# The first eight modulation (ada) slabs all go through plain fp32 matmuls; the hi/lo split counters and the slab prefetch are renumbered

A Trainium2 kernel in raw Bass, reviewed for correctness before it was run.

## The reference

~~~python
import jax, jax.numpy as jnp
from jax import lax
import numpy as np
D_MODEL = 1024
BATCH = 1
SEQ = 512
DEPTH = 1
DEC_BATCH = 8
DEC_SEQ = 1
PAST_LEN = 4096
PAGE_SIZE = 128
D_CONV = D_MODEL
CONV_K = 31
GLA_HEADS = 4
GLA_DK = D_MODEL // 2
GLA_DV = D_MODEL
GLA_HK = GLA_DK // GLA_HEADS
GLA_HV = GLA_DV // GLA_HEADS
GLA_RANK = 16
GLA_TAU = 16.0
GLA_CHUNK = 64
D_FF = ((8 * D_MODEL // 3 + 255) // 256) * 256
N_ADA = 9
EPS = 1e-6
IN_SPLITS = (D_CONV, D_CONV, GLA_DK, GLA_DK, GLA_DV, GLA_DV, GLA_RANK, D_MODEL, D_MODEL)
N_IN = sum(IN_SPLITS)
kernel_name = 'hybrid_conformer_gla_decoder_step'
def rms_norm(x, g):
    xf = x.astype(jnp.float32)
    y = xf * lax.rsqrt(jnp.mean(xf * xf, axis=-1, keepdims=True) + EPS)
    return (y * g.astype(jnp.float32)).astype(x.dtype)
def layer_norm(x, g, b):
    xf = x.astype(jnp.float32)
    mu = jnp.mean(xf, axis=-1, keepdims=True)
    var = jnp.mean(jnp.square(xf - mu), axis=-1, keepdims=True)
    y = (xf - mu) * lax.rsqrt(var + EPS) * g.astype(jnp.float32) + b.astype(jnp.float32)
    return y.astype(x.dtype)
def modulate(h, shift, scale):
    return h * (1 + scale[:, None, :]) + shift[:, None, :]
def swiglu(h, w_gate, w_up, w_down):
    return (jax.nn.silu(h @ w_gate) * (h @ w_up)) @ w_down
def causal_depthwise_conv(u, buf, w, b):
    upad = jnp.concatenate([buf.astype(u.dtype), u], axis=1)
    y = lax.conv_general_dilated(upad, w[:, None, :].astype(u.dtype), window_strides=(1,), padding='VALID',
                                 dimension_numbers=('NWC', 'WIO', 'NWC'), feature_group_count=u.shape[-1])
    return y + b, upad[:, -(CONV_K - 1):]
def gla_chunked(q, k, v, log_a, s0):
    bsz, t_len, n_h, _ = q.shape
    blk = min(GLA_CHUNK, t_len)
    n_c = -(-t_len // blk)
    pad = n_c * blk - t_len
    def prep(a):
        a = jnp.pad(a.astype(jnp.float32), ((0, 0), (0, pad), (0, 0), (0, 0)))
        return a.reshape(bsz, n_c, blk, n_h, a.shape[-1]).transpose(1, 0, 3, 2, 4)
    mask = jnp.tril(jnp.ones((blk, blk), dtype=bool))
    def step(s, inp):
        qc, kc, vc, lac = inp
        bc = jnp.cumsum(lac, axis=2)
        o_inter = jnp.einsum('bhtk,bhkv->bhtv', qc * jnp.exp(bc), s)
        diff = bc[:, :, :, None, :] - bc[:, :, None, :, :]
        decay = jnp.exp(jnp.where(mask[:, :, None], diff, -jnp.inf))
        scores = jnp.einsum('bhtk,bhsk,bhtsk->bhts', qc, kc, decay)
        o_intra = jnp.einsum('bhts,bhsv->bhtv', scores, vc)
        b_last = bc[:, :, -1:, :]
        s_new = jnp.exp(b_last[:, :, 0, :, None]) * s + jnp.einsum('bhsk,bhsv->bhkv', kc * jnp.exp(b_last - bc), vc)
        return s_new, o_inter + o_intra
    s_fin, o = lax.scan(step, s0.astype(jnp.float32), (prep(q), prep(k), prep(v), prep(log_a)))
    o = o.transpose(1, 0, 3, 2, 4).reshape(bsz, n_c * blk, n_h, v.shape[-1])[:, :t_len]
    return o, s_fin
def decoder(x, c, conv_state, gla_state, w_ada, b_ada, norm_ffn1, ffn1_gate, ffn1_up, ffn1_down,
            norm_mix, w_in, conv_w, conv_b, conv_ln_g, conv_ln_b, w_conv_out, w_alpha, b_alpha,
            gla_norm, w_gla_out, w_out, norm_ffn2, ffn2_gate, ffn2_up, ffn2_down,
            norm_final, w_ada_final, b_ada_final):
    bsz, t_len, _ = x.shape
    c_act = jax.nn.silu(c)
    split_idx = np.cumsum(IN_SPLITS)[:-1]
    new_conv, new_gla = [], []
    for i in range(DEPTH):
        mod = c_act @ w_ada[i] + b_ada[i]
        sh1, sc1, gt1, sh2, sc2, gt2, sh3, sc3, gt3 = jnp.split(mod, N_ADA, axis=-1)
        h = modulate(rms_norm(x, norm_ffn1[i]), sh1, sc1)
        x = x + 0.5 * gt1[:, None, :] * swiglu(h, ffn1_gate[i], ffn1_up[i], ffn1_down[i])
        h = modulate(rms_norm(x, norm_mix[i]), sh2, sc2)
        z = h @ w_in[i]
        ca, cb, q, k, v, r, a_lr, g_conv, g_gla = jnp.split(z, split_idx, axis=-1)
        u = ca * jax.nn.sigmoid(cb)
        d, conv_new = causal_depthwise_conv(u, conv_state[i], conv_w[i], conv_b[i])
        y_conv = jax.nn.silu(layer_norm(d, conv_ln_g[i], conv_ln_b[i])) @ w_conv_out[i]
        log_a = jax.nn.log_sigmoid((a_lr @ w_alpha[i] + b_alpha[i]).astype(jnp.float32)) / GLA_TAU
        qh = q.reshape(bsz, t_len, GLA_HEADS, GLA_HK) * (GLA_HK ** -0.5)
        kh = k.reshape(bsz, t_len, GLA_HEADS, GLA_HK)
        vh = v.reshape(bsz, t_len, GLA_HEADS, GLA_HV)
        lah = log_a.reshape(bsz, t_len, GLA_HEADS, GLA_HK)
        o, s_new = gla_chunked(qh, kh, vh, lah, gla_state[i])
        o = rms_norm(o, gla_norm[i].reshape(GLA_HEADS, GLA_HV)).reshape(bsz, t_len, GLA_DV).astype(x.dtype)
        y_gla = (o * jax.nn.silu(r)) @ w_gla_out[i]
        merged = jax.nn.sigmoid(g_conv) * y_conv + jax.nn.sigmoid(g_gla) * y_gla
        x = x + gt2[:, None, :] * (merged @ w_out[i])
        h = modulate(rms_norm(x, norm_ffn2[i]), sh3, sc3)
        x = x + 0.5 * gt3[:, None, :] * swiglu(h, ffn2_gate[i], ffn2_up[i], ffn2_down[i])
        new_conv.append(conv_new.astype(conv_state.dtype))
        new_gla.append(s_new.astype(gla_state.dtype))
    shf, scf = jnp.split(c_act @ w_ada_final + b_ada_final, 2, axis=-1)
    y = modulate(rms_norm(x, norm_final), shf, scf)
    return y, jnp.stack(new_conv), jnp.stack(new_gla)
def setup_inputs(seed: int = 0) -> dict:
    key = jax.random.key(seed)
    ks = jax.random.split(key, 40)
    def nrm(k, shape, scale):
        return jax.random.normal(k, shape, dtype=jnp.float32) * scale
    def gain(k, shape):
        return 1.0 + nrm(k, shape, 0.02)
    L = DEPTH
    return {
        'x_prompt': nrm(ks[0], (BATCH, SEQ, D_MODEL), 1.0),
        'x_sample': nrm(ks[1], (DEC_BATCH, DEC_SEQ, D_MODEL), 1.0),
        'c_prompt': nrm(ks[2], (BATCH, D_MODEL), 1.0),
        'c_sample': nrm(ks[3], (DEC_BATCH, D_MODEL), 1.0),
        'state_conv': nrm(ks[4], (L, DEC_BATCH, CONV_K - 1, D_CONV), 0.5),
        'state_gla': nrm(ks[5], (L, DEC_BATCH, GLA_HEADS, GLA_HK, GLA_HV), 0.5),
        'w_ada': nrm(ks[6], (L, D_MODEL, N_ADA * D_MODEL), 0.5 * D_MODEL ** -0.5),
        'b_ada': nrm(ks[7], (L, N_ADA * D_MODEL), 0.01),
        'norm_ffn1': gain(ks[8], (L, D_MODEL)),
        'ffn1_gate': nrm(ks[9], (L, D_MODEL, D_FF), D_MODEL ** -0.5),
        'ffn1_up': nrm(ks[10], (L, D_MODEL, D_FF), D_MODEL ** -0.5),
        'ffn1_down': nrm(ks[11], (L, D_FF, D_MODEL), D_FF ** -0.5),
        'norm_mix': gain(ks[12], (L, D_MODEL)),
        'w_in': nrm(ks[13], (L, D_MODEL, N_IN), D_MODEL ** -0.5),
        'conv_w': nrm(ks[14], (L, CONV_K, D_CONV), CONV_K ** -0.5),
        'conv_b': nrm(ks[15], (L, D_CONV), 0.02),
        'conv_ln_g': gain(ks[16], (L, D_CONV)),
        'conv_ln_b': nrm(ks[17], (L, D_CONV), 0.02),
        'w_conv_out': nrm(ks[18], (L, D_CONV, D_MODEL), D_CONV ** -0.5),
        'w_alpha': nrm(ks[19], (L, GLA_RANK, GLA_DK), GLA_RANK ** -0.5),
        'b_alpha': nrm(ks[20], (L, GLA_DK), 0.1),
        'gla_norm': gain(ks[21], (L, GLA_DV)),
        'w_gla_out': nrm(ks[22], (L, GLA_DV, D_MODEL), GLA_DV ** -0.5),
        'w_out': nrm(ks[23], (L, D_MODEL, D_MODEL), D_MODEL ** -0.5),
        'norm_ffn2': gain(ks[24], (L, D_MODEL)),
        'ffn2_gate': nrm(ks[25], (L, D_MODEL, D_FF), D_MODEL ** -0.5),
        'ffn2_up': nrm(ks[26], (L, D_MODEL, D_FF), D_MODEL ** -0.5),
        'ffn2_down': nrm(ks[27], (L, D_FF, D_MODEL), D_FF ** -0.5),
        'norm_final': gain(ks[28], (D_MODEL,)),
        'w_ada_final': nrm(ks[29], (D_MODEL, 2 * D_MODEL), 0.5 * D_MODEL ** -0.5),
        'b_ada_final': nrm(ks[30], (2 * D_MODEL,), 0.01),
    }
def reference(x_prompt, x_sample, c_prompt, c_sample, state_conv, state_gla,
              w_ada, b_ada, norm_ffn1, ffn1_gate, ffn1_up, ffn1_down,
              norm_mix, w_in, conv_w, conv_b, conv_ln_g, conv_ln_b, w_conv_out, w_alpha, b_alpha,
              gla_norm, w_gla_out, w_out, norm_ffn2, ffn2_gate, ffn2_up, ffn2_down,
              norm_final, w_ada_final, b_ada_final):
    weights = (w_ada, b_ada, norm_ffn1, ffn1_gate, ffn1_up, ffn1_down,
               norm_mix, w_in, conv_w, conv_b, conv_ln_g, conv_ln_b, w_conv_out, w_alpha, b_alpha,
               gla_norm, w_gla_out, w_out, norm_ffn2, ffn2_gate, ffn2_up, ffn2_down,
               norm_final, w_ada_final, b_ada_final)
    bp = x_prompt.shape[0]
    zero_conv = jnp.zeros((DEPTH, bp, CONV_K - 1, D_CONV), dtype=state_conv.dtype)
    zero_gla = jnp.zeros((DEPTH, bp, GLA_HEADS, GLA_HK, GLA_HV), dtype=state_gla.dtype)
    y_prompt, conv_p, gla_p = decoder(x_prompt, c_prompt, zero_conv, zero_gla, *weights)
    y_sample, conv_s, gla_s = decoder(x_sample, c_sample, state_conv, state_gla, *weights)
    return (y_prompt, y_sample, conv_p, gla_p, conv_s, gla_s)
_drawn_inputs = setup_inputs
def setup_inputs(seed=0):
    import zlib
    import numpy as np
    out = dict(_drawn_inputs(seed))
    spreads = {}
    factors = {'norm_ffn1': 8.0,
     'conv_b': 8.0,
     'conv_ln_g': 64.0,
     'conv_ln_b': 64.0,
     'gla_norm': 64.0,
     'norm_ffn2': 22.698,
     'norm_final': 7.582,
     'b_ada_final': 4.214}
    for name, (base, spread) in spreads.items():
        noise = np.random.default_rng([zlib.crc32(name.encode()), seed]).standard_normal(out[name].shape)
        drawn = base * np.exp(spread * noise) if base else spread * noise
        out[name] = __import__('jax').numpy.asarray(drawn.astype(out[name].dtype))
    for name, factor in factors.items():
        out[name] = (out[name] * factor).astype(out[name].dtype)
    return out
~~~

## The kernel before

This version passed the check below.

Parts that the change does not touch are left out, as marked.

~~~python
from contextlib import ExitStack
import numpy as np
import concourse.bass as bass
from concourse import mybir
F32 = mybir.dt.float32
F32R = mybir.dt.float32r
BF16 = mybir.dt.bfloat16
U16 = mybir.dt.uint16
ALU = mybir.AluOpType
ACT = mybir.ActivationFunctionType
AX_X = mybir.AxisListType.X
P = 128
D = 1024
KT = D // P
NP = 512
NS = 8
N = NP + NS
HALF = N // 2
FF = 2816
TAPS = 31
HEADS = 4
DK = 128
DV = 256
RANK = 16
CH = 128
NC = NP // CH
LEVELS = [64, 32, 16, 8, 4, 2, 1]
EPS = 1e-6
UP = TAPS - 1 + N
GROUPS = [8, 8, 6]
W_IN = {"ca": 0, "cb": 1024, "q": 2048, "k": 2560, "v": 3072, "r": 4096, "a": 5120,
        "gc": 5136, "gg": 6160}
VECS = ["norm_ffn1", "norm_mix", "norm_ffn2", "norm_final", "conv_b", "conv_ln_g", "conv_ln_b",
        "gla_norm", "b_alpha"]
VROW = {name: 8 * j for j, name in enumerate(VECS)}
NVEC = 8 * 8 + 4
TAPS_AT = [1, 2, 1, 1, 2, 0, 1, 2, 1, 2, 2, 0]
TAPS2_AT = [0, 0, 1, 1, 1, 2, 0, 0, 1, 1, 1, 0]
HIDDEN0 = 2
CONSTS = 30
CONSTS_START = 3
CONSTS_SMALL = 7
NADA = 88
(SH1, SC1, GT1, SH2, SC2, GT2, SH3, SC3, GT3, SHF, SCF) = range(11)
class Lin:
    def __init__(self, base, per=0, i=None):
        self.base, self.per, self.i = base, per, i
    def __add__(self, k):
        return Lin(self.base + k, self.per, self.i)
    def half(self):
        return Lin(self.base // 2, self.per // 2, self.i)
    def value(self, mul=1, add=0):
        v = self.base * mul + add
        return v if self.i is None else self.i * (self.per * mul) + v
class Chain:
# ... lines 56 to 67 left out
        self.eng.wait_ge(self.sem, self.n.value(add=-back))
    def link(self, ins):
        self.mark(ins)
        self.wait()
def bodies(eng, count, peel):
    if peel:
        yield None, 0
    with eng.Fori(0, count - peel) as i:
        yield i, peel
ADA0 = 8
ADA_SLABS = NADA // 2
FIRST = [4, 0, 5, 1, 6, 2, 7, 3]
SPLIT_AT = [2, 4, 5, 6]
ADA_UP = [ADA0, ADA0 + GROUPS[0] + 4, ADA0 + GROUPS[0] + GROUPS[1] + 8]
ADA_DOWN = [ADA_UP[g] + GROUPS[g] for g in range(3)]
def plan():
    at, n = {}, 0
    for name, units in ([(f"{w}1_{g}", u) for g in range(3) for w, u in (("up", GROUPS[g] * 2), ("down", 8))]
                        + [("conv", 16), ("alr", 4), ("qk", 8), ("v", 8), ("gates", 24),
                           ("yconv", 8), ("ygla", 8), ("out", 8)]
                        + [(f"{w}2_{g}", u) for g in range(3) for w, u in (("up", GROUPS[g] * 2), ("down", 8))]):
        at[name] = n
        n += units
    return at, n
def decoder_step(nc, a, o):
    at, UNITS = plan()
    A = {k: v for k, v in a.items()}
    with ExitStack() as ctx:
        def sb(name, shape, dt=F32):
            return ctx.enter_context(nc.sbuf_tensor(name, shape, dt))
        def overlay(*views):
            out = []
            for name, shape, dt in views[:-1]:
                with nc.sbuf_tensor(name, shape, dt) as t:
# ... lines 102 to 105 left out
        def sem(name):
            return ctx.enter_context(nc.semaphore(name))
# ... lines 108 to 113 left out
        BF = 2 * KT * N
# ... lines 115 to 122 left out
        with ExitStack() as c2:
            for nm in ("f_hi", "f_lo"):
                f_hl.append(c2.enter_context(nc.sbuf_tensor(nm, [P, KT, N], F32R)))
# ... lines 126 to 129 left out
        E_ = wk("E").rearrange("p (b n) -> p b n", b=2)
        M_ = wk("M").rearrange("p (b n) -> p b n", b=2)
        EB = wk("EB")
        QS = wk("QS")
        SC = wk("SC")
        KTK = wk("KTK").rearrange("p (c n) -> p c n", c=NC)
        VH = wk("VH").rearrange("p (c n) -> p c n", c=NC)
        SB = wk("SB").rearrange("p (c n) -> p c n", c=NC)
        ST = wk("ST").rearrange("p (b n) -> p b n", b=NS)
# ... lines 139 to 169 left out
        x_rows_d = nc.dram_tensor("x_rows_d", [NS, 4 * N], F32, kind="Internal").ap()
# ... lines 171 to 178 left out
        def ada_slot(m):
            slot = m.base % 2
            loads = (m + (-ADA0 - slot)).half() + (ADA0 + 5) // 6 + 1
            return raw_a[:, slot], s_araw[slot], loads.value(16)
        def first_slot(i):
            slot = i % 6
            return raw_a[:, slot] if slot < 2 else raw_w[:, slot - 2], s_araw[slot], 16 * (i // 6 + 1)
        pu = [ctx.enter_context(nc.psum_tensor(f"pu{p}", [P, 2, 512], F32)) for p in range(2)]
        pg = ctx.enter_context(nc.psum_tensor("pg", [P, 4, 512], F32))
        gates_d = nc.dram_tensor("gates_d", [3, KT, P, N], F32, kind="Internal").ap()
# ... lines 189 to 236 left out
        MIX = {"k": 1, "qs": 2, 7: 10} | {l: l + 3 for l in range(7)}
# ... lines 238 to 244 left out
        def _(sp):
            def cols(w, c, k=KT, r0=0):
                v = w[r0:r0 + k * P, :].rearrange("(k p) n -> p k n", p=P)
                return v[:, :, bass.ds(c if isinstance(c, int) else sp.snap(c), 256)]
            def load(n, slot, src, k=KT):
                if n.i is not None or n.base >= 4:
                    sp.wait_ge(s_lo, n.value(add=-2))
                    sp.sem_inc(s_free, 1)
                sp.dma_start(raw[:, slot, 0:k, :], src).then_inc(s_raw[slot], 16)
            def pair(n, w, c, c2=None, k=KT, r0=0):
                load(n, 0, cols(w, c, k, r0), k)
# ... lines 256 to 280 left out
                    pair(Lin(at[name], 4, i), A[w][0], i * 512)
            ffn(2)
            yp = o["y_prompt"][0].rearrange("(c p) d -> p c d", p=P)
            for a, b in ((0, 4), (4, 6), (6, 8)):
                sp.wait_ge(s_ye, b)
                sp.dma_start(yp[:, :, a * P:b * P], ytok[:, :, a * P:b * P]).then_inc(s_fin, 16)
            sp.wait_ge(s_yse, 1)
            sp.dma_start(o["y_sample"].rearrange("b t d -> (b t) d"), ysrow).then_inc(s_fin, 16)
            sp.wait_ge(s_fin, 64)
        @block.gpsimd
        def _(pool):
            def ada_load(m, w, c):
                pool.wait_ge(s_wal, m.value(add=-5))
                pool.sem_inc(s_afree, 1)
                dst, s_loaded, _ = ada_slot(m)
                v = w.rearrange("(k p) n -> p k n", p=P)
                pool.dma_start(dst, v[:, :, bass.ds(c, 256)]).then_inc(s_loaded, 16)
            def first_load(i):
                if i >= 6:
                    pool.wait_ge(s_ad, i - 5)
                dst, s_loaded, _ = first_slot(i)
                v = w_ada.rearrange("(k p) n -> p k n", p=P)
                pool.dma_start(dst, v[:, :, FIRST[i] * 256:FIRST[i] * 256 + 256]).then_inc(s_loaded, 16)
            nc.gpsimd.memset(ident[:], 0.0).then_inc(s_const, 1)
            nc.gpsimd.memset(ones[:], 1.0).then_inc(s_const, 1)
            pool.wait_ge(s_const, 1)
            nc.gpsimd.affine_select(out=ident[:], in_=ident[:], compare_op=ALU.not_equal, fill=1.0,
                                    base=0, pattern=[[-1, P]], channel_multiplier=1).then_inc(s_const, 1)
            first_load(0)
            nc.gpsimd.memset(sel[:], 0.0).then_inc(s_const, 1)
            for j in range(2):
                pool.wait_ge(s_const, CONSTS_START + 1 + j)
# ... lines 313 to 323 left out
                n += 1
                for base, step in ((0, 1), (h - 1, -1)):
                    pool.wait_ge(s_const, n)
                    nc.gpsimd.affine_select(out=v, in_=v, compare_op=ALU.is_ge, fill=0.0, base=base,
                                            pattern=[[-step * 2 * h, P // (2 * h)], [0, 2], [0, h]],
                                            channel_multiplier=step).then_inc(s_const, 1)
                    n += 1
            nc.gpsimd.affine_select(out=masks[:, 7, :], in_=masks[:, 7, :], compare_op=ALU.not_equal,
                                    fill=1.0, base=0, pattern=[[-1, P]], channel_multiplier=1
                                    ).then_inc(s_const, 1)
            assert n + 1 == CONSTS
            pool.wait_ge(s_ad, ADA0)
            with pool.Fori(0, (36 - ADA0) // 2) as i:
                for j in range(2):
                    ada_load(Lin(ADA0 + j, 2, i), w_ada, i * 512 + 256 * (ADA0 + j))
            with pool.Fori(0, 4) as i:
                for j in range(2):
                    ada_load(Lin(36 + j, 2, i), A["w_ada_final"], i * 512 + 256 * j)
            pool.dma_start(o["conv_s"][0, :, 0:TAPS - 2, :], A["state_conv"][0, :, 1:TAPS - 1, :]
                           ).then_inc(s_cpy, 16)
            pool.wait_ge(s_te, 5)
            pool.wait_ge(s_tp, 3 + KT)
            rows_st = A["state_conv"][0].rearrange("(g b) j f -> g (b j) f", g=2)
            for g in range(2):
                pool.dma_start(convs[0:120, g * D:(g + 1) * D], rows_st[g]).then_inc(s_ld["st"], 16)
            st_in = A["state_gla"][0].rearrange("b h k v -> h k b v")
            st_out = o["gla_s"][0].rearrange("b h k v -> h k b v")
            pool.wait_ge(s_done, at["conv"])
            pool.dma_start(walpha, A["w_alpha"][0]).then_inc(s_ld["wa"], 16)
            pool.dma_start(ST, st_in[0]).then_inc(s_st, 16)
            pool.wait_ge(s_x, 3 * KT)
# ... lines 355 to 382 left out
        def _(pe):
            mm = nc.tensor.matmul
            def weights_and_psum(n, p):
                pe.wait_ge(s_lo, n.value(add=1))
                if n.i is not None or n.base >= 2:
                    pe.wait_ge(s_evac[p], n.half().value())
            def unit(n, p, hi, lo, k_tiles=KT, ready=None, done=1):
                weights_and_psum(n, p)
# ... lines 391 to 407 left out
                    if k == 1 and between is not None:
                        between()
                    for p in range(2):
                        for j, (w, m) in enumerate(((w_hi, hi), (w_hi, lo), (w_lo, hi))):
                            for e in range(2):
                                last = mm(pu[p][:, e, 0:HALF], w[p][:, k, :], m[:, k, e * HALF:(e + 1) * HALF],
                                          start=(k == 0 and j == 0), stop=(k == KT - 1 and j == 2))
                        if k == KT - 1:
                            last.then_inc(s_done, 1)
            def ada(m):
                slot = m.base % 2
                pe.wait_ge(s_ar, m.value(add=-1))
                pe.wait_ge(s_wal, m.value(1, -3))
                for k in range(KT):
                    for j in range(2):
                        last = mm(pg[0:20, 2 + slot, 0:256], c_hl[:, k, :], wa[slot][:, j, k, :],
                                  start=(k == 0 and j == 0), stop=(k == KT - 1 and j == 1))
                last.then_inc(s_ad, 1)
            def ada_transpose(m):
                slot = m.base % 2
                if m.i is not None or m.base >= 2:
                    pe.wait_ge(s_mod, m.value(add=-1))
                pe.wait_ge(s_ar, m.value(1, 1))
                for e in range(2):
                    last = mm(pg[:, slot, 10 * e:10 * e + 10], rows_a[:, slot, e * P:(e + 1) * P], sel[:],
                              start=True, stop=True)
                last.then_inc(s_at, 1)
            def sums(src, ps=pg):
                for e in range(2):
                    last = mm(ps[:, e, 0:HALF], ones[:], src[:, e * HALF:(e + 1) * HALF],
                              start=True, stop=True)
                return last
            def norm_sums(q):
                pe.wait_ge(s_sqf, KT * (q + 1))
                sums(sg[:, 2, :]).then_inc(s_ss, 1)
            def first_ada(i):
                if i >= 2:
                    pe.wait_ge(s_ar, i - 1)
                rows_ps = pg[:, 2 + i % 2, 0:256]
                if i in SPLIT_AT:
                    j = SPLIT_AT.index(i)
                    pe.wait_ge(s_c, 2)
                    pe.wait_ge(s_wal, j + 1)
                    for k in range(KT):
                        for e in range(2):
                            last = mm(rows_ps[0:20], c_hl[:, k, :], wa[j % 2][:, e, k, :],
                                      start=(k == 0 and e == 0), stop=(k == KT - 1 and e == 1))
                else:
                    src, s_loaded, v = first_slot(i)
                    pe.wait_ge(s_te, 1)
                    pe.wait_ge(s_loaded, v)
                    for k in range(KT):
                        last = mm(rows_ps[0:10], c_f[:, k, :], src[:, k, :], start=(k == 0), stop=(k == KT - 1))
                last.then_inc(s_ad, 1)
            def first_transpose(i):
                slot = i % 2
                pe.wait_ge(s_ar, i + 1)
                if i >= 2:
                    pe.wait_ge(s_mod, i - 1)
                for e in range(2):
                    half = slice(e * P, (e + 1) * P)
                    if i in SPLIT_AT:
                        last = mm(pg[:, slot, 10 * e:10 * e + 10], rows_a[:, slot, half], sel[:], start=True, stop=True)
                    else:
                        last = nc.tensor.transpose(pg[:, slot, 10 * e:10 * e + 10], rows_a[0:10, slot, half],
                                                   ident[0:10, 0:10])
                last.then_inc(s_at, 1)
            pe.wait_ge(s_const, CONSTS_START)
            pe.wait_ge(s_ld["c"], 32)
            for t in range(KT):
                last = nc.tensor.transpose(pg[:, 0, 10 * t:10 * t + 9], crow[:, t * P:(t + 1) * P], ident[0:9, 0:9])
            last.then_inc(s_tp, 1)
            first_ada(0)
            pe.wait_ge(s_ld["x"], 64)
            for t in range(KT):
                if t >= 4:
                    pe.wait_ge(s_td if t % 2 else s_te, (2 + t // 2 - 2) if t % 2 == 0 else t // 2 - 1)
                for c in range(4):
                    last = nc.tensor.transpose(pu[t % 4 // 2][:, t % 2, c * P:(c + 1) * P],
                                               xtok[:, c, t * P:(t + 1) * P], ident[:])
                last.then_inc(s_tp, 1)
            pe.wait_ge(s_ld["xs"], 16)
            for t in range(KT):
                last = nc.tensor.transpose(pg[:, 0, NS * t:NS * t + NS], xsrow[:, t * P:(t + 1) * P], ident[0:NS, 0:NS])
            last.then_inc(s_tp, 1)
            pe.wait_ge(s_ld["vec"], 16 * len(VECS))
            pe.wait_ge(s_ld["b"], 32)
# ... lines 495 to 497 left out
            for g in range(2):
                last = nc.tensor.transpose(pg[:, 1, 160 + g * 124:160 + g * 124 + 124], cwrow[:, g, :],
                                           ident[0:124, 0:124])
            last.then_inc(s_tp, 1)
            first_ada(1)
            pe.wait_ge(s_const, CONSTS_SMALL)
            pe.wait_ge(s_td, 6)
            first_transpose(0)
            first_ada(2)
            first_transpose(1)
            pe.wait_ge(s_te, 5)
            pe.wait_ge(s_sqf, KT)
            sums(sg[:, 2, :], pu[1]).then_inc(s_ss, 1)
            for i in range(3, ADA0):
                first_ada(i)
                first_transpose(i - 1)
            def rest():
                first_transpose(ADA0 - 1)
                pe.wait_ge(s_const, CONSTS)
            def ffn(which):
                def ada_part(c, m, i):
                    if which == 1:
                        (ada_transpose if c % 2 else ada)(Lin(m + c // 2, 2, i))
                for g in range(3):
                    n0 = at[f"up{which}_{g}"]
                    for i, k in bodies(pe, GROUPS[g] // 2, g == 0):
                        if g == 0 and i is None:
                            unit_pair(Lin(n0), h_hi, h_lo, s_h, (which - 1) * 3 * KT, rest if which == 1 else None)
                        for c in range(4):
                            if g or i is not None or c >= 2:
                                unit(Lin(n0 + 4 * k + c, 4, i), c % 2, h_hi, h_lo)
                            ada_part(c, ADA_UP[g] + 2 * k, i)
# ... lines 530 to 574 left out
            def logits(h):
                b = 2 * (h % 2)
                if h == 0:
                    pe.wait_ge(s_evac[0], at["alr"] // 2 + 2)
                    pe.wait_ge(s_ld["wa"], 16)
                    pe.wait_ge(s_cts, 1)
                elif h >= 2:
# ... lines 582 to 595 left out
            def v_transposes(i, k, e):
                for p in range(2):
                    pe.wait_ge(s_evac[p], Lin(at["v"] + 4 * k + 2 * e, 4, i).half().value(add=1))
                if i is not None or e:
                    pe.wait_ge(s_v, Lin(2 * k + e, 2, i).value())
# ... lines 601 to 621 left out
            def k_transposes(h):
                pe.wait_ge(s_gm, h.value(10, MIX["k"]))
                for c in range(NC):
                    nc.tensor.transpose(pg[:, 2, c * CH:(c + 1) * CH], M_[:, 0, c * CH:(c + 1) * CH], ident[:])
                nc.tensor.transpose(pg[0:NS, 3, 0:DK], M_[:, 0, NP:N], ident[:]).then_inc(s_kt, 1)
            def chunk_states(h):
                pe.wait_ge(s_kr, h.value(2, 2))
# ... lines 629 to 729 left out
        def _(act):
            af = nc.scalar.activation
            chain = Chain(act, s_ac)
            def split_hi(n, p, slot):
                act.wait_ge(s_raw[slot], n.half().half().value(16, 16))
                nc.scalar.copy(w_hi[p][:], raw[:, slot, :, p * P:(p + 1) * P]).then_inc(s_hi, 1)
            def step(n, more=True):
                act.wait_ge(s_done, n.value(1, 1))
                if more:
                    c = n.base % 4
                    split_hi(n + 2, c % 2, ((c + 2) // 2) % 2)
            def ada_split(m):
                act.wait_ge(s_ad, m.value(add=-1))
                src, s_loaded, v = ada_slot(m)
                act.wait_ge(s_loaded, v)
                nc.scalar.copy(wa[m.base % 2][:, 0], src).then_inc(s_wah, 1)
            def first_split(j):
                i = SPLIT_AT[j]
                if j == 1:
                    act.wait_ge(s_tp, 3 + KT)
                if j >= 2:
                    act.wait_ge(s_ad, SPLIT_AT[j - 2] + 1)
                src, s_loaded, v = first_slot(i)
                act.wait_ge(s_loaded, v)
                nc.scalar.copy(wa[j % 2][:, 0], src).then_inc(s_wah, 1)
            def first_rows(i):
                slot = i % 2
                r = 20 if i in SPLIT_AT else 10
                if i >= 2:
                    act.wait_ge(s_at, i - 1)
                act.wait_ge(s_ad, i + 1)
                nc.scalar.copy(rows_a[0:r, slot], pg[0:r, 2 + slot, 0:256]).then_inc(s_ar, 1)
            def ada_rows(m):
                slot = m.base % 2
                if m.i is not None or m.base >= 2:
                    act.wait_ge(s_at, m.value(add=-1))
                act.wait_ge(s_ad, m.value(1, 1))
                nc.scalar.copy(rows_a[:, slot], pg[0:20, 2 + slot, 0:256]).then_inc(s_ar, 1)
            def psum(p):
                return pu[p][:, :, 0:HALF]
            def square(q, t, src, s=None, v=0):
                if t.i is not None or t.base >= 2:
                    act.wait_ge(s_sqf, t.value(add=KT * q - 1))
                if s is not None:
                    act.wait_ge(s, t.value(add=v + 1))
                af(sg[:, t.base % 2, :], tile(src, t.value()), ACT.Square).then_inc(s_sq, 1)
            def rstd(ss, ps=pg):
                act.wait_ge(s_ss, ss)
                chain.link(af(halves(sg[:, 3, :]), ps[:, 0:2, 0:HALF], ACT.Ln, scale=1 / D, bias=eps[:]))
                af(sg[:, 3, :], sg[:, 3, :], ACT.Exp, scale=-0.5).then_inc(s_root, 1)
            def modulate(j, sc, sh, tiles=range(KT)):
                for t in tiles:
# ... lines 782 to 785 left out
                    act.wait_ge(s_hf, KT * j + t + 1)
                    nc.scalar.copy(h_hi[:, t, 0:NP], full).then_inc(s_hh, 1)
            act.dma_start(crow[0:1, :], A["c_prompt"]).then_inc(s_ld["c"], 16)
            act.dma_start(crow[1:9, :], A["c_sample"]).then_inc(s_ld["c"], 16)
# ... lines 790 to 800 left out
            cwr = A["conv_w"][0].rearrange("j (t n) -> (j t) n", n=P)
            for g in range(2):
                act.dma_start(cwrow[:, g, :], cwr[g * 124:(g + 1) * 124, :]).then_inc(s_ld["cw"], 16)
            act.wait_ge(s_cf, 1)
            act.wait_ge(s_tp, 1)
            af(c_f[:, :, 0:9], pg[:, 0, 0:80].rearrange("p (t n) -> p t n", n=10)[:, :, 0:9], ACT.Silu
               ).then_inc(s_te, 1)
            act.wait_ge(s_te, 1)
            nc.scalar.copy(c_hl[:, :, 0:10], c_f[:]).then_inc(s_c, 1)
            for t in range(0, KT, 2):
                act.wait_ge(s_tp, 2 + t)
                nc.scalar.copy(x[:, t, 0:NP], pu[t % 4 // 2][:, 0, :]).then_inc(s_te, 1)
            first_split(0)
            first_rows(0)
            act.wait_ge(s_te, 5)
            act.wait_ge(s_td, 5)
            for t in range(0, 4):
                square(0, Lin(t), x)
            first_rows(1)
            for t in range(4, KT):
                square(0, Lin(t), x)
            first_split(1)
            first_rows(2)
            rstd(1, pu[1])
            first_rows(3)
            first_split(2)
            first_rows(4)
            first_split(3)
            first_rows(5)
            modulate(0, SC1, SH1, range(0, 2))
            first_rows(6)
            split_hi(Lin(0), 0, 0)
            split_hi(Lin(1), 1, 0)
            modulate(0, SC1, SH1, range(2, 4))
            first_rows(7)
            modulate(0, SC1, SH1, range(4, KT))
            for m in range(ADA0, ADA0 + 2):
                ada_split(Lin(m))
            def ffn(which):
                def ada_part(c, m, i):
# ... lines 841 to 843 left out
                for g in range(3):
                    n0 = at[f"up{which}_{g}"]
                    a0 = (which - 1) * (FF // P) + sum(GROUPS[:g])
                    for i, k0 in bodies(act, GROUPS[g] // 2, n0 == 0):
                        for c in range(4):
# ... lines 849 to 854 left out
                            else:
                                act.wait_ge(s_evac[c % 2], n.half().value(1, 1))
                                nc.scalar.copy(tile(f_hi, Lin(2 * k0 + c - 2, 2, i).value()), sg[:, c - 2, :]
                                               ).then_inc(s_ahi, 1)
# ... lines 859 to 875 left out
            def conv_units(i, n0, per):
                for c in range(4):
                    n = Lin(n0 + c, per, i)
                    step(n)
                    if c < 2:
                        if i is not None:
                            act.wait_ge(s_evac[c], n.half().value())
                        af(halves(sg[:, c, :]), psum(c), ACT.Sigmoid).then_inc(s_evac[c], 1)
                    elif i is None:
# ... lines 885 to 894 left out
            for e in (1, 0):
                nc.scalar.copy(alr[:, e * HALF:(e + 1) * HALF], pu[0][0:RANK, e, 0:HALF]).then_inc(s_evac[e], 2)
            for c in range(2):
                act.wait_ge(s_raw[1], Lin(n).half().half().value(16, 16))
                act.sem_inc(s_hi, 1)
            for c in range(2, 4):
# ... lines 901 to 916 left out
            for i, k in bodies(act, 2, 1):
                for c in range(4):
                    step(Lin(at["qk"] + 4 * k + c, 4, i))
                    af(halves(tile(qk, Lin(2 * c + k, 1, i).value())), psum(c % 2), ACT.Copy,
                       scale=DK ** -0.5 if i is None else 1.0).then_inc(s_evac[c % 2], 1)
                    if i is None:
                        if c == 0:
# ... lines 924 to 935 left out
            with act.Fori(0, 2) as i:
                for c in range(4):
                    step(Lin(at["v"] + c, 4, i))
                    nc.scalar.copy(halves(sg[:, c, :]), psum(c % 2)).then_inc(s_evac[c % 2], 1)
                    if c >= 2:
                        e = c - 2
# ... lines 942 to 960 left out
            with act.Fori(0, 2) as i:
                for hh in range(2):
                    h = Lin(hh, 2, i)
                    for s in range(6):
                        gate(i, 6 * hh + s)
                        if s == 0:
                            af(EB, tile(lb, h.value()), ACT.Exp, scale=1 / 16).then_inc(s_ge, 1)
                            act.wait_ge(s_gd, h.value(8, 1))
                            af(E_[:, 0, :], E_[:, 0, :], ACT.Exp, scale=1 / 16).then_inc(s_ge, 1)
                            nc.scalar.copy(VH, vtok[:, :, bass.ds(h.value(DV), DV)]).then_inc(s_gk, 1)
                            exp(h, 0)
                            exp(h, 1)
                        if s == 1:
                            act.wait_ge(s_kt, h.value(1, 1))
                            nc.scalar.copy(KTK, pg[:, 2, :].rearrange("p (c n) -> p c n", c=NC)).then_inc(s_kr, 1)
                            nc.scalar.copy(ks8[:], pg[0:NS, 3, 0:DK]).then_inc(s_kr, 1)
                            exp(h, 2)
                            exp(h, 3)
# ... lines 979 to 983 left out
                        if s == 5:
# ... lines 985 to 988 left out
                            act.wait_ge(s_o, h.value(2, 2))
                            nc.scalar.copy(dst[:, :, 0:NP], pg[:, 2:4, :]).then_inc(s_oe, 1)
                for j in range(4):
                    act.wait_ge(s_gsp[j], i * 48 + 48)
# ... lines 993 to 998 left out
            for t in range(KT):
# ... lines 1000 to 1002 left out
                act.wait_ge(s_hf, 2 * KT + t + 1)
                nc.scalar.copy(h_hi[:, t, :], d[:, t, :]).then_inc(s_hh, 1)
            def o_roots(h):
                for j in (h, h + 1):
# ... lines 1007 to 1012 left out
            for i, k in bodies(act, 2, 1):
# ... lines 1014 to 1017 left out
                for c in range(4):
# ... lines 1019 to 1023 left out
                    act.wait_ge(s_of, t.value(add=1))
                    nc.scalar.copy(tile(o_hi, t.value()), tile(qk, t.value())).then_inc(s_oh, 1)
            with act.Fori(0, 2) as i:
                for c in range(4):
                    step(Lin(at["ygla"] + c, 4, i))
                    act.wait_ge(s_mf, i * 4 + (c + 1))
                    nc.scalar.copy(tile(h_hi, i * 4 + c), sg[:, c % 2, :]).then_inc(s_mh, 1)
            for i, k in bodies(act, 2, 1):
                for c in range(4):
# ... lines 1033 to 1042 left out
            act.wait_ge(s_yt, 1)
            nc.scalar.copy(ysrow.rearrange("p (e n) -> p e n", e=2), pu[0][0:NS, :, :]).then_inc(s_yse, 1)
        @block.vector
        def _(dve):
            V = nc.vector
            chain = Chain(dve, s_dv)
            conv = Chain(dve, s_cv)
            def split_lo(n, p, slot):
                dve.wait_ge(s_raw[slot], n.half().half().value(16, 16))
                dve.wait_ge(s_hi, n.value(1, 1))
                V.tensor_tensor(w_lo[p][:], raw[:, slot, :, p * P:(p + 1) * P], w_hi[p][:].bitcast(F32),
                                ALU.subtract).then_inc(s_lo, 1)
            def step(n, more=True):
                dve.wait_ge(s_done, n.value(1, 1))
                if more:
                    c = n.base % 4
                    split_lo(n + 2, c % 2, ((c + 2) // 2) % 2)
            def psum(p):
                return pu[p][:, :, 0:HALF]
            def part(j):
                return mod[:, 8 * j:8 * j + 8, :]
            def vec(r):
                return vt[:, r:r + KT].unsqueeze(2).to_broadcast([P, KT, 10])
            def ada_split(m):
                slot = m.base % 2
                dve.wait_ge(s_wah, m.value(1, -3))
                V.tensor_tensor(wa[slot][:, 1], ada_slot(m)[0], wa[slot][:, 0].bitcast(F32), ALU.subtract
                                ).then_inc(s_wal, 1)
            def first_split(j):
                dve.wait_ge(s_wah, j + 1)
                V.tensor_tensor(wa[j % 2][:, 1], first_slot(SPLIT_AT[j])[0], wa[j % 2][:, 0].bitcast(F32), ALU.subtract
                                ).then_inc(s_wal, 1)
            def first_out(i):
                m = FIRST[i]
                dve.wait_ge(s_at, i + 1)
                bias = vt[:, NVEC + 2 * m:NVEC + 2 * m + 2].unsqueeze(2).to_broadcast([P, 2, 10])
                V.tensor_tensor(mod[:, 2 * m:2 * m + 2, :], pg[:, i % 2, 0:20].rearrange("p (t c) -> p t c", t=2),
                                bias, ALU.add).then_inc(s_mod, 1)
                if i % 2:
                    dve.wait_ge(s_mod, i + 1)
                    sc = mod[:, 8 * SC1 + i - 1:8 * SC1 + i + 1, :]
                    gain = vt[:, VROW["norm_ffn1"] + i - 1:VROW["norm_ffn1"] + i + 1].unsqueeze(2).to_broadcast([P, 2, 10])
                    chain.link(V.scalar_tensor_tensor(sc, sc, 1.0, gain, ALU.add, ALU.mult))
# ... lines 1086 to 1113 left out
            def first_tiles(t):
# ... lines 1115 to 1125 left out
                for k in (t, t + 1):
                    dve.wait_ge(s_hh, k + 1)
                    V.tensor_tensor(h_lo[:, k, 0:NP], sg[:, k % 2, 0:NP], h_hi[:, k, 0:NP].bitcast(F32),
                                    ALU.subtract).then_inc(s_h, 1)
            def modulate(j, sc, sh, final=False):
                rstd(j + 1)
# ... lines 1132 to 1153 left out
                for t in range(KT):
# ... lines 1155 to 1160 left out
                    if not final:
                        dve.wait_ge(s_hh, KT * j + t + 1)
                        V.tensor_tensor(h_lo[:, t, 0:NP], sg[:, t % 2, 0:NP], h_hi[:, t, 0:NP].bitcast(F32),
                                        ALU.subtract).then_inc(s_h, 1)
            def residual(n, m, gt):
                p = n.base % 2
# ... lines 1167 to 1172 left out
                V.tensor_tensor(t8[:, p, :], ps[:, 1, NP - HALF:HALF], g(1, 9), ALU.mult).then_inc(s_evac[p], 1)
                dve.wait_ge(s_evac[p], n.half().value(1, 1))
                V.tensor_tensor(tile(x, m, NP, N), tile(x, m, NP, N), t8[:, p, :], ALU.add).then_inc(s_x, 1)
            V.memset(c_f[:], 0.0).then_inc(s_cf, 1)
            V.memset(t8[:], 0.0).then_inc(s_a, HIDDEN0)
            dve.wait_ge(s_c, 1)
            V.tensor_tensor(c_hl[:, :, 10:20], c_f[:], c_hl[:, :, 0:10].bitcast(F32), ALU.subtract).then_inc(s_c, 1)
            for t in range(1, KT, 2):
                dve.wait_ge(s_tp, 2 + t)
                V.tensor_copy(x[:, t, 0:NP], pu[t % 4 // 2][:, 1, :]).then_inc(s_td, 1)
            dve.wait_ge(s_tp, 2 + KT)
            V.tensor_copy(x[:, :, NP:N], pg[:, 0, 0:KT * NS].rearrange("p (t n) -> p t n", n=NS)).then_inc(s_td, 1)
            dve.wait_ge(s_tp, 3 + KT)
            V.tensor_copy(vt[:], pg[:, 1, 0:NVEC + NADA])
            V.tensor_copy(cw[:], pg[:, 1, 160:160 + TAPS * KT]).then_inc(s_td, 1)
            first_split(0)
            for t in range(4):
                add_square(0, Lin(t))
            first_out(0)
            for t in range(4, KT):
                add_square(0, Lin(t))
            first_out(1)
            first_split(1)
            rstd(1, pu[1])
            dve.wait_ge(s_rstd, 1)
            first_out(2)
            first_split(2)
            first_out(3)
            first_split(3)
            first_tiles(0)
            first_out(4)
            first_out(5)
            split_lo(Lin(0), 0, 0)
            split_lo(Lin(1), 1, 0)
            first_tiles(2)
            first_out(6)
            first_tiles(4)
            first_out(7)
            first_tiles(6)
            for m in range(ADA0, ADA0 + 2):
                ada_split(Lin(m))
            def ffn(which, gt):
# ... lines 1215 to 1220 left out
                for g in range(3):
                    n0 = at[f"up{which}_{g}"]
                    a1 = a0 + sum(GROUPS[:g])
                    for i, k0 in bodies(dve, GROUPS[g] // 2, n0 == 0):
                        for c in range(4):
                            n = Lin(n0 + 4 * k0 + c, 4, i)
                            step(n)
                            if c >= 2:
                                p = c % 2
                                s = sg[:, p, :]
                                dve.wait_ge(s_evac[p], (n + (-2)).half().value(1, 1))
                                V.tensor_tensor(halves(s), halves(s), psum(p), ALU.mult).then_inc(s_evac[p], 1)
                                t = Lin(2 * k0 + p, 2, i)
                                dve.wait_ge(s_ahi, t.value(add=a1 + 1))
                                V.tensor_tensor(tile(f_lo, t.value()), s, tile(f_hi, t.value()).bitcast(F32),
                                                ALU.subtract).then_inc(s_a, 1)
                            ada_part(c, ADA_UP[g] + 2 * k0, i)
                    if g == 0:
# ... lines 1239 to 1275 left out
            def conv_units(i, n0, per, t0, taps=False):
                for c in range(4):
                    n = Lin(n0 + c, per, i)
                    step(n)
                    if c >= 2:
                        p = c % 2
                        dve.wait_ge(s_evac[p], (n + (-2)).half().value(1, 1))
                        V.tensor_tensor(halves(tile(u, t0 + p, TAPS - 1, UP)), halves(sg[:, p, :]), psum(p),
                                        ALU.mult).then_inc(s_evac[p], 1)
# ... lines 1285 to 1295 left out
            for c in range(2):
                dve.wait_ge(s_raw[1], Lin(n).half().half().value(16, 16))
                dve.wait_ge(s_hi, n + 3 + c)
                dve.sem_inc(s_lo, 1)
# ... lines 1300 to 1559 left out
_INS = ["x_prompt", "x_sample", "c_prompt", "c_sample", "state_conv", "state_gla", "w_ada", "b_ada", "norm_ffn1",
# ... lines 1561 to 1563 left out
_OUTS = {"y_prompt": (1, NP, D), "y_sample": (NS, 1, D), "conv_p": (1, 1, TAPS - 1, D),
         "gla_p": (1, 1, HEADS, DK, DV), "conv_s": (1, NS, TAPS - 1, D), "gla_s": (1, NS, HEADS, DK, DV)}
def kernel(**inputs):
# ... lines 1567 to 1570 left out
    a = {k: nc.dram_tensor(f"in_{k}", arrays[f"in_{k}"].shape, F32, kind="ExternalInput").ap() for k in _INS}
    o = {k: nc.dram_tensor(f"out_{k}", s, F32, kind="ExternalOutput").ap() for k, s in _OUTS.items()}
# ... lines 1573 to 1576 left out
~~~

## The change

The kernel's prologue computes the first eight slabs of the modulation matrix, four as direct fp32 products and four as hi/lo split products. The change drops the split path there, so ScalarE and VectorE no longer prepare `wa` for those slabs, and TensorE multiplies `c_f` by the raw weights each time. Since the split counters `s_wah` and `s_wal` now start from zero at slab `ADA0`, the later waits are rebased. The first pair of slab loads is peeled so that it starts as soon as the prologue's matmuls are done.

~~~diff
--- before.py
+++ after.py
@@ -76,9 +76,8 @@
         yield i, peel
 ADA0 = 8
 ADA_SLABS = NADA // 2
 FIRST = [4, 0, 5, 1, 6, 2, 7, 3]
-SPLIT_AT = [2, 4, 5, 6]
 ADA_UP = [ADA0, ADA0 + GROUPS[0] + 4, ADA0 + GROUPS[0] + GROUPS[1] + 8]
 ADA_DOWN = [ADA_UP[g] + GROUPS[g] for g in range(3)]
 def plan():
     at, n = {}, 0
@@ -289,10 +288,11 @@
             sp.wait_ge(s_fin, 64)
         @block.gpsimd
         def _(pool):
             def ada_load(m, w, c):
-                pool.wait_ge(s_wal, m.value(add=-5))
-                pool.sem_inc(s_afree, 1)
+                if m.i is not None:
+                    pool.wait_ge(s_wal, m.value(add=-ADA0 - 1))
+                    pool.sem_inc(s_afree, 1)
                 dst, s_loaded, _ = ada_slot(m)
                 v = w.rearrange("(k p) n -> p k n", p=P)
                 pool.dma_start(dst, v[:, :, bass.ds(c, 256)]).then_inc(s_loaded, 16)
             def first_load(i):
@@ -332,11 +332,12 @@
                                     fill=1.0, base=0, pattern=[[-1, P]], channel_multiplier=1
                                     ).then_inc(s_const, 1)
             assert n + 1 == CONSTS
             pool.wait_ge(s_ad, ADA0)
-            with pool.Fori(0, (36 - ADA0) // 2) as i:
+            for i, k in bodies(pool, (36 - ADA0) // 2, 1):
                 for j in range(2):
-                    ada_load(Lin(ADA0 + j, 2, i), w_ada, i * 512 + 256 * (ADA0 + j))
+                    c = 256 * (ADA0 + 2 * k + j)
+                    ada_load(Lin(ADA0 + 2 * k + j, 2, i), w_ada, c if i is None else i * 512 + c)
             with pool.Fori(0, 4) as i:
                 for j in range(2):
                     ada_load(Lin(36 + j, 2, i), A["w_ada_final"], i * 512 + 256 * j)
             pool.dma_start(o["conv_s"][0, :, 0:TAPS - 2, :], A["state_conv"][0, :, 1:TAPS - 1, :]
@@ -416,9 +417,9 @@
                             last.then_inc(s_done, 1)
             def ada(m):
                 slot = m.base % 2
                 pe.wait_ge(s_ar, m.value(add=-1))
-                pe.wait_ge(s_wal, m.value(1, -3))
+                pe.wait_ge(s_wal, m.value(1, -ADA0))
                 for k in range(KT):
                     for j in range(2):
                         last = mm(pg[0:20, 2 + slot, 0:256], c_hl[:, k, :], wa[slot][:, j, k, :],
                                   start=(k == 0 and j == 0), stop=(k == KT - 1 and j == 1))
@@ -442,36 +443,22 @@
                 sums(sg[:, 2, :]).then_inc(s_ss, 1)
             def first_ada(i):
                 if i >= 2:
                     pe.wait_ge(s_ar, i - 1)
-                rows_ps = pg[:, 2 + i % 2, 0:256]
-                if i in SPLIT_AT:
-                    j = SPLIT_AT.index(i)
-                    pe.wait_ge(s_c, 2)
-                    pe.wait_ge(s_wal, j + 1)
-                    for k in range(KT):
-                        for e in range(2):
-                            last = mm(rows_ps[0:20], c_hl[:, k, :], wa[j % 2][:, e, k, :],
-                                      start=(k == 0 and e == 0), stop=(k == KT - 1 and e == 1))
-                else:
-                    src, s_loaded, v = first_slot(i)
-                    pe.wait_ge(s_te, 1)
-                    pe.wait_ge(s_loaded, v)
-                    for k in range(KT):
-                        last = mm(rows_ps[0:10], c_f[:, k, :], src[:, k, :], start=(k == 0), stop=(k == KT - 1))
+                src, s_loaded, v = first_slot(i)
+                pe.wait_ge(s_te, 1)
+                pe.wait_ge(s_loaded, v)
+                for k in range(KT):
+                    last = mm(pg[0:10, 2 + i % 2, 0:256], c_f[:, k, :], src[:, k, :], start=(k == 0), stop=(k == KT - 1))
                 last.then_inc(s_ad, 1)
             def first_transpose(i):
                 slot = i % 2
                 pe.wait_ge(s_ar, i + 1)
                 if i >= 2:
                     pe.wait_ge(s_mod, i - 1)
                 for e in range(2):
-                    half = slice(e * P, (e + 1) * P)
-                    if i in SPLIT_AT:
-                        last = mm(pg[:, slot, 10 * e:10 * e + 10], rows_a[:, slot, half], sel[:], start=True, stop=True)
-                    else:
-                        last = nc.tensor.transpose(pg[:, slot, 10 * e:10 * e + 10], rows_a[0:10, slot, half],
-                                                   ident[0:10, 0:10])
+                    last = nc.tensor.transpose(pg[:, slot, 10 * e:10 * e + 10], rows_a[0:10, slot, e * P:(e + 1) * P],
+                                               ident[0:10, 0:10])
                 last.then_inc(s_at, 1)
             pe.wait_ge(s_const, CONSTS_START)
             pe.wait_ge(s_ld["c"], 32)
             for t in range(KT):
@@ -513,8 +500,9 @@
                 first_transpose(i - 1)
             def rest():
                 first_transpose(ADA0 - 1)
                 pe.wait_ge(s_const, CONSTS)
+                pe.wait_ge(s_c, 2)
             def ffn(which):
                 def ada_part(c, m, i):
                     if which == 1:
                         (ada_transpose if c % 2 else ada)(Lin(m + c // 2, 2, i))
@@ -742,24 +730,14 @@
                 act.wait_ge(s_ad, m.value(add=-1))
                 src, s_loaded, v = ada_slot(m)
                 act.wait_ge(s_loaded, v)
                 nc.scalar.copy(wa[m.base % 2][:, 0], src).then_inc(s_wah, 1)
-            def first_split(j):
-                i = SPLIT_AT[j]
-                if j == 1:
-                    act.wait_ge(s_tp, 3 + KT)
-                if j >= 2:
-                    act.wait_ge(s_ad, SPLIT_AT[j - 2] + 1)
-                src, s_loaded, v = first_slot(i)
-                act.wait_ge(s_loaded, v)
-                nc.scalar.copy(wa[j % 2][:, 0], src).then_inc(s_wah, 1)
             def first_rows(i):
                 slot = i % 2
-                r = 20 if i in SPLIT_AT else 10
                 if i >= 2:
                     act.wait_ge(s_at, i - 1)
                 act.wait_ge(s_ad, i + 1)
-                nc.scalar.copy(rows_a[0:r, slot], pg[0:r, 2 + slot, 0:256]).then_inc(s_ar, 1)
+                nc.scalar.copy(rows_a[0:10, slot], pg[0:10, 2 + slot, 0:256]).then_inc(s_ar, 1)
             def ada_rows(m):
                 slot = m.base % 2
                 if m.i is not None or m.base >= 2:
                     act.wait_ge(s_at, m.value(add=-1))
@@ -809,24 +787,20 @@
             nc.scalar.copy(c_hl[:, :, 0:10], c_f[:]).then_inc(s_c, 1)
             for t in range(0, KT, 2):
                 act.wait_ge(s_tp, 2 + t)
                 nc.scalar.copy(x[:, t, 0:NP], pu[t % 4 // 2][:, 0, :]).then_inc(s_te, 1)
-            first_split(0)
             first_rows(0)
             act.wait_ge(s_te, 5)
             act.wait_ge(s_td, 5)
             for t in range(0, 4):
                 square(0, Lin(t), x)
             first_rows(1)
             for t in range(4, KT):
                 square(0, Lin(t), x)
-            first_split(1)
             first_rows(2)
             rstd(1, pu[1])
             first_rows(3)
-            first_split(2)
             first_rows(4)
-            first_split(3)
             first_rows(5)
             modulate(0, SC1, SH1, range(0, 2))
             first_rows(6)
             split_hi(Lin(0), 0, 0)
@@ -1064,14 +1038,10 @@
             def vec(r):
                 return vt[:, r:r + KT].unsqueeze(2).to_broadcast([P, KT, 10])
             def ada_split(m):
                 slot = m.base % 2
-                dve.wait_ge(s_wah, m.value(1, -3))
+                dve.wait_ge(s_wah, m.value(1, -ADA0))
                 V.tensor_tensor(wa[slot][:, 1], ada_slot(m)[0], wa[slot][:, 0].bitcast(F32), ALU.subtract
-                                ).then_inc(s_wal, 1)
-            def first_split(j):
-                dve.wait_ge(s_wah, j + 1)
-                V.tensor_tensor(wa[j % 2][:, 1], first_slot(SPLIT_AT[j])[0], wa[j % 2][:, 0].bitcast(F32), ALU.subtract
                                 ).then_inc(s_wal, 1)
             def first_out(i):
                 m = FIRST[i]
                 dve.wait_ge(s_at, i + 1)
@@ -1184,22 +1154,18 @@
             V.tensor_copy(x[:, :, NP:N], pg[:, 0, 0:KT * NS].rearrange("p (t n) -> p t n", n=NS)).then_inc(s_td, 1)
             dve.wait_ge(s_tp, 3 + KT)
             V.tensor_copy(vt[:], pg[:, 1, 0:NVEC + NADA])
             V.tensor_copy(cw[:], pg[:, 1, 160:160 + TAPS * KT]).then_inc(s_td, 1)
-            first_split(0)
             for t in range(4):
                 add_square(0, Lin(t))
             first_out(0)
             for t in range(4, KT):
                 add_square(0, Lin(t))
             first_out(1)
-            first_split(1)
             rstd(1, pu[1])
             dve.wait_ge(s_rstd, 1)
             first_out(2)
-            first_split(2)
             first_out(3)
-            first_split(3)
             first_tiles(0)
             first_out(4)
             first_out(5)
             split_lo(Lin(0), 0, 0)
~~~

## The check

The check is the build for the chip, then a run in the instruction-level simulator with its race detector on. The run must end, and the outputs must be finite and agree with the reference within bounds. The ways it can end:

A. it passes
B. a data race: two accesses to the same memory (SBUF, PSUM or DRAM) that nothing orders, a PSUM bank conflict among them
C. a semaphore race: a wait that different increments can meet, or an increment or clear that is not ordered with a wait and can change what the wait sees
D. deadlock or hang: instructions wait on each other for ever, whether the build finds the cycle, the simulator stops, or the run times out
E. NaN or inf turns up in an output or on the way
F. wrong values: finite, but they differ from the reference by more than the check allows
G. a read of memory that was never written or still holds another tile's data, or an access out of bounds
H. the build refuses the kernel: no space, an operand or instruction that the hardware rules do not allow, or a check of the builder such as low-precision accumulation
I. the chip stops the program with an error

## The review, before the run

**Split counters (highest risk).** `s_wah` and `s_wal` each rise by one per split. Before the change, four `first_split` calls came first, so after slab m the count was 4 + (m − 8) + 1 = m − 3. The old waits, `m.value(1, -3)`, match that exactly.

Now nothing precedes slab 8, so the count after slab m is m − 8 + 1 = m − 7. The new waits in `ada_split` (VectorE) and `ada` (TensorE) are `m.value(1, -ADA0)`, which is m − 8. `Lin.value(mul, add)` returns `base * mul + add`, so slab 8 gives 0 and slab 9 gives 1. Every wait asks for the previous slab's split. The correct offset is `1 - ADA0`.

**Does anything else order VectorE's `ada_split(8)`?**
- It reads `wa[0][:, 0]`, written by ScalarE's `nc.scalar.copy(wa[m.base % 2][:, 0], src)`, and raw slot 0, written by the Pool-queue DMA. VectorE has no wait on `s_araw`. Its only link to the DMA was through `s_wah`, because ScalarE waits on `s_loaded` before copying.
- The last earlier VectorE wait on ScalarE is `dve.wait_ge(s_hh, k + 1)` in `first_tiles(6)`, which reaches 8. ScalarE raises `s_hh` to 8 at the end of `modulate(0, SC1, SH1, range(4, KT))`, before its own `ada_split(8)`.
- So `dve.wait_ge(s_wah, 0)` is met at once. VectorE reads `wa[0][:, 0]` after one short subtract, with ScalarE's copy of 2048 elements per partition pending or running.
- The slab DMA starts only after `pool.wait_ge(s_ad, ADA0)`, so it is also unordered with VectorE's read.

The Trainium skill's architecture page says that engines run independently and synchronise only through semaphores, so program order on ScalarE does not protect VectorE. Slab 9 has the same gap, since its wait of 1 is met by slab 8's copy.

**TensorE.** `ada(8)` waits for `s_wal >= 0`, so its matmuls on `wa[0]` are not ordered with the VectorE subtract that writes the low half. This is a second unordered pair, reached later.

**Uninitialised data.** The deleted splits were the earlier writers of `wa` through this path. The early read could therefore meet NaN or an overlay's old contents. That is a consequence of the same missing order, and could be the first report if the value check fires before the race check.

**Prefetch, checked safe.** Reloading slot m % 2 needs slab m − 2 split, which is m − 9. The new wait `m.value(add=-ADA0 - 1)` is m − 9, so slab 10 waits for 1. This line was shifted by four correctly; the other two were shifted by five. The peeled pair needs no such wait, because `s_ad >= 8` means TensorE has finished reading raw slots 0 and 1 (i = 6, 7).

**Peeled loop, safe.** Slabs 8 and 9 are peeled. Then 13 trips use base 10 + j and column `i * 512 + 256 * (10 + j)`, ending at slab 35. The final-modulation loop at 36 is unchanged.

**First eight matmuls, safe.** `c_f` is ordered by `s_te`, weights by `s_loaded`, PSUM rows by `s_ar`, and transposes by `s_mod`. The fp32 path was already used for i = 0, 1, 3 and 7. Rows 10 to 19 of `rows_a` are first written by `ada_rows`, which copies 20 rows before `ada_transpose` reads them.

**`c_hl`, safe.** The wait for its low half moved to `rest()` as `pe.wait_ge(s_c, 2)`, before the first `ada`.

**The `s_tp` wait dropped with `first_split(1)`, safe.** ScalarE's next write to `wa[1]` waits for `s_ad >= 8`, and TensorE issues those matmuls after the transposes that raise `s_tp`.

**Numerics and deadlock.** Plain fp32 should be no worse than the split. The rebased waits are no stricter than before, so they add no cycle.

Least trust: `dve.wait_ge(s_wah, m.value(1, -ADA0))`.

A 3%, B 80%, C 2%, D 1%, E 6%, F 2%, G 4%, H 2%, I 0%.
Forecast: B.

## The result

The version failed with a data race.

~~~text
RaceCondition: Single-core race (core 0)
READ(raw_a) without proper synchronization with prior op WRITE(raw_a) that updates ada_raw0_loaded to 48, but this READ only waited on ada_raw0_loaded >= 32. The prior op is SDMA packets on SWDGE queue 0 (qPoolDynamic) engines 0,1,2,3,4,5,6,7,8,9,10,11,12,13,14,15 (#8 on engine 0).
Prior Instruction I-688 :  PL DMACopy wait:S[ada_rows_in_psum]>=8 out=[dt.float32@raw_a_set:[[4096, 128], [256, 8], [1, 256]]] in=[dt.float32@in_w_ada_set+2048:[[9216, 128], [1179648, 8], [1, 256]]] queue=qPoolDynamic mode=Copy oob_is_err=True cce_op=AluOpType.bypass single_packet=False ant_dge_precooked=False  update:S[ada_raw0_loaded]+=16
Current Instruction I-9834 : DVE TensorTensor wait:S[ada_hi_ready]>=0 out=[dt.float32r@wa0_set+2048:[[4096, 128], [1, 2048]]] in=[dt.float32@raw_a_set:[[4096, 128], [1, 2048]], dt.float32@wa0_set:[[4096, 128], [1, 2048]]] op=AluOpType.subtract  update:S[ada_lo_ready]++1
~~~

## The repair

A later version passed the same check. Against the failing version:

~~~diff
--- before.py
+++ after.py
@@ -412,19 +412,19 @@
                         for j, (w, m) in enumerate(((w_hi, hi), (w_hi, lo), (w_lo, hi))):
                             for e in range(2):
                                 last = mm(pu[p][:, e, 0:HALF], w[p][:, k, :], m[:, k, e * HALF:(e + 1) * HALF],
                                           start=(k == 0 and j == 0), stop=(k == KT - 1 and j == 2))
                         if k == KT - 1:
                             last.then_inc(s_done, 1)
             def ada(m):
                 slot = m.base % 2
                 pe.wait_ge(s_ar, m.value(add=-1))
-                pe.wait_ge(s_wal, m.value(1, -ADA0))
+                pe.wait_ge(s_wal, m.value(1, 1 - ADA0))
                 for k in range(KT):
                     for j in range(2):
                         last = mm(pg[0:20, 2 + slot, 0:256], c_hl[:, k, :], wa[slot][:, j, k, :],
                                   start=(k == 0 and j == 0), stop=(k == KT - 1 and j == 1))
                 last.then_inc(s_ad, 1)
             def ada_transpose(m):
                 slot = m.base % 2
                 if m.i is not None or m.base >= 2:
                     pe.wait_ge(s_mod, m.value(add=-1))
@@ -1033,19 +1033,19 @@
                     split_lo(n + 2, c % 2, ((c + 2) // 2) % 2)
             def psum(p):
                 return pu[p][:, :, 0:HALF]
             def part(j):
                 return mod[:, 8 * j:8 * j + 8, :]
             def vec(r):
                 return vt[:, r:r + KT].unsqueeze(2).to_broadcast([P, KT, 10])
             def ada_split(m):
                 slot = m.base % 2
-                dve.wait_ge(s_wah, m.value(1, -ADA0))
+                dve.wait_ge(s_wah, m.value(1, 1 - ADA0))
                 V.tensor_tensor(wa[slot][:, 1], ada_slot(m)[0], wa[slot][:, 0].bitcast(F32), ALU.subtract
                                 ).then_inc(s_wal, 1)
             def first_out(i):
                 m = FIRST[i]
                 dve.wait_ge(s_at, i + 1)
                 bias = vt[:, NVEC + 2 * m:NVEC + 2 * m + 2].unsqueeze(2).to_broadcast([P, 2, 10])
                 V.tensor_tensor(mod[:, 2 * m:2 * m + 2, :], pg[:, i % 2, 0:20].rearrange("p (t c) -> p t c", t=2),
                                 bias, ALU.add).then_inc(s_mod, 1)
                 if i % 2:
~~~

## Which parts matter

Each of these was run through the same check:

- only the part of the repair at lines 421 to 421 (from `pe.wait_ge(s_wal, m.value(1, -ADA0))`) of the failing version: failed with a data race, as before
- only the part of the repair at lines 1042 to 1042 (from `dve.wait_ge(s_wah, m.value(1, -ADA0))`) of the failing version: failed with a data race ("RaceCondition: Single-core race (core 0) / READ(wa0) without proper synchronization with prior op WRITE(wa0) which is Activation instruction #63, but this READ is only synchronized with Activation instructions through #62. / Prior Instruction I-7987 : ACT TensorCopy wait:S[ada_raw0_loaded]>=48 out=[dt.float32r@wa0_set:[[4096, 128], [1, 2048]]] in=[dt.float32@raw_a_set:[[4096, 128], [1, 2048]]]  update:S[ada_hi_ready]++1")

## Why

**The fault.** Two rebased waits ask for one split too few. `ada_split` on VectorE has `dve.wait_ge(s_wah, m.value(1, -ADA0))`, and `ada` on TensorE has `pe.wait_ge(s_wal, m.value(1, -ADA0))`.

Each split raises its counter by one. With the four `first_split` calls, the count after slab m was 4 + (m − 8) + 1 = m − 3, which the old waits asked for. Without them it is (m − 8) + 1 = m − 7. The new waits ask for m − 8, the count that stands before slab m's own split. For slab 8 that is 0, a wait that never blocks.

**How the message comes about.** The current instruction is VectorE's `ada_split(8)`. It waits on `S[ada_hi_ready]>=0`, writes `wa0_set+2048` (the low half of `wa[0]`), and reads `raw_a_set` at offset 0 (raw slot 0) and `wa0_set`.

The prior instruction is the peeled load of slab 8. It waits on `S[ada_rows_in_psum]>=8`, and its source starts at `in_w_ada_set+2048`, which is column 256·8.

The semaphore values agree. `first_load(0)` brings slot 0's counter to 16, `first_load(6)` to 32 and the slab 8 load to 48. `ada_slot` gives the same: 0 + (8 + 5) // 6 + 1 = 3 loads, so 48.

In the code printed, VectorE has no direct wait on that counter. One path by which it knows of 32 is `first_ada(6)`, `first_rows(6)`, `first_transpose(6)` and `first_out(6)`. Its only path to 48 in that code runs through ScalarE, which waits for 48 in `act.wait_ge(s_loaded, v)`, copies and raises `s_wah`. A wait for 0 cuts that path.

**The repair.** Both waits become `m.value(1, 1 - ADA0)`, which is m − 7.
- On VectorE, the wait now implies that ScalarE's copy of slab m is done. That copy had waited for the load, so both inputs are ordered.
- On TensorE, the wait implies that VectorE's subtract is done and, through it, ScalarE's copy.

These edges wait on the real producers, so they cure the fault and do not merely silence the check.

**Both lines are needed, as the part runs show.**
- With only line 421 repaired, the check fails as before, since VectorE's early read remains.
- With only line 1042 repaired, it fails on a READ of `wa0` against ScalarE's copy (Activation #63), synchronised only through #62. The reading instruction is not printed. VectorE's read is ordered by then, and the remaining reader in the code printed is TensorE's `ada`, still waiting for 0 at slab 8.

**Not part of the fault.** The repair leaves these lines alone, and the repaired version passes:
- the all-fp32 first eight slabs and the ten-row `first_rows` copy;
- `pe.wait_ge(s_c, 2)` in `rest`;
- the peeled Pool loop and its wait `m.value(add=-ADA0 - 1)`. That wait is m − 9, exactly the count after slab m − 2, the previous user of the raw slot.

**Not settled.** The check stopped at its first report, so no run shows the races at slab 9 or later, though the same arithmetic applies there. No run shows whether the outputs would have been wrong.

## On a chip

Yes, it could do harm: VectorE may subtract before the load has landed or before ScalarE has written the high half, and TensorE may multiply by unfinished halves, so the modulation values could be wrong with no error raised. This rests on the Trainium skill's architecture page, by which engines are ordered only by semaphores, and its DMA page, by which data has landed only at the full completion count. No chip run is shown, and whether the timing would expose it is open.

## The review in hindsight

The review was right, in letter and in cause. The deciding step was to count splits per slab before and after: "the count after slab m is m − 8 + 1 = m − 7", against waits of m − 8. It gave the correct offset, `1 - ADA0`, which is the repair. It also traced why VectorE loses its order with the slab DMA: "Its only link to the DMA was through `s_wah`". That is the pair the tool reported.

Counting m − 9 for the split of slab m − 2 cleared the Pool wait, and the repaired version keeps that line. The review also noted that it was shifted by four where the other two were shifted by five.

One real gap concerns TensorE. The review said its matmuls "are not ordered with the VectorE subtract that writes the low half" and named only that pair. The first matmul (j = 0) reads the high half, written by ScalarE. With line 1042 alone repaired, the reported conflict was with ScalarE's copy.

## What to carry to other kernels

When a change removes early increments of a running semaphore, recompute the count after each producer step and compare it with every wait on that semaphore. A wait of zero at the first use is a wait that orders nothing. Waits rebased together that keep the same dependency should move by the same amount as the counter; here the correct one moved by four and the two wrong ones by five. Where a consumer knows of a DMA only through another engine's semaphore, a wait that is one short can lose the order with the DMA as well.
